# A change to a kernel

A Trainium2 kernel in raw Bass. Each change is traced through the code before it is run; then its result is given, and at the end why.

## The inputs

From the reference program:

~~~python
D_MODEL = 1024
BATCH = 1
SEQ = 1024
DEPTH = 1
RET_HEADS = 4
RET_HD = 64
GDN_HEADS = 4
GDN_HD = 128
HG_HEADS = 4
HG_HD = 64
RET_W = RET_HEADS * RET_HD
GDN_W = GDN_HEADS * GDN_HD
HG_W = HG_HEADS * HG_HD
MIX_W = RET_W + GDN_W + HG_W
CHUNK = 64
CONV_W = 4
ROPE_BASE = 10000.0
N_GROUPS = 4
EXP_PER_GROUP = 8
N_EXPERTS = N_GROUPS * EXP_PER_GROUP
TOP_K = 2
D_EXPERT = 512
MOE_BLOCK = 256
EPS = 1e-6
_SPLITS = (RET_W,) * 4 + (GDN_W,) * 3 + (GDN_HEADS, GDN_HEADS, GDN_W) + (HG_W,) * 4
IN_W = sum(_SPLITS)
_SPLIT_IDX = tuple(int(v) for v in np.cumsum(_SPLITS)[:-1])
kernel_name = 'hybrid_ret_gdn_hgrn2_hmoe'
_drawn_inputs = setup_inputs
def setup_inputs(seed: int = 0) -> dict:
    key = jax.random.key(seed)
    ks = jax.random.split(key, 20)
    f32 = jnp.float32
    def nrm(k, shape, scale):
        return jax.random.normal(k, shape, f32) * scale
    return {
        'x': nrm(ks[0], (BATCH, SEQ, D_MODEL), 1.0),
        'w_in': nrm(ks[1], (DEPTH, D_MODEL, IN_W), D_MODEL ** -0.5),
        'w_out': nrm(ks[2], (DEPTH, MIX_W, D_MODEL), MIX_W ** -0.5),
        'gdn_conv': nrm(ks[3], (DEPTH, CONV_W, 3 * GDN_W), CONV_W ** -0.5),
        'gdn_a_log': jnp.log(jax.random.uniform(ks[4], (DEPTH, GDN_HEADS), f32, 1.0, 16.0)),
        'gdn_dt_bias': nrm(ks[5], (DEPTH, GDN_HEADS), 0.5) - 2.0,
        'ret_norm': 1.0 + nrm(ks[6], (DEPTH, RET_W), 0.02),
        'gdn_norm': 1.0 + nrm(ks[7], (DEPTH, GDN_HD), 0.02),
        'hgrn_norm': 1.0 + nrm(ks[8], (DEPTH, HG_W), 0.02),
        'hgrn_lower_bounds': nrm(ks[9], (DEPTH, HG_W), 0.5),
        'attn_norm': 1.0 + nrm(ks[10], (DEPTH, D_MODEL), 0.02),
        'ffn_norm': 1.0 + nrm(ks[11], (DEPTH, D_MODEL), 0.02),
        'router_group': nrm(ks[12], (DEPTH, D_MODEL, N_GROUPS), D_MODEL ** -0.5),
        'router_expert': nrm(ks[13], (DEPTH, D_MODEL, N_EXPERTS), D_MODEL ** -0.5),
        'w_gate': nrm(ks[14], (DEPTH, N_EXPERTS, D_MODEL, D_EXPERT), D_MODEL ** -0.5),
        'w_up': nrm(ks[15], (DEPTH, N_EXPERTS, D_MODEL, D_EXPERT), D_MODEL ** -0.5),
        'w_down': nrm(ks[16], (DEPTH, N_EXPERTS, D_EXPERT, D_MODEL), D_EXPERT ** -0.5),
        'final_norm': 1.0 + nrm(ks[17], (D_MODEL,), 0.02),
    }
def setup_inputs(seed=0):
    import zlib
    import numpy as np
    out = dict(_drawn_inputs(seed))
    spreads = {}
    factors = {'ret_norm': 16.064,
     'gdn_norm': 13.272,
     'hgrn_norm': 18.575,
     'final_norm': 8.275,
     'ffn_norm': 4.179}
    for name, (base, spread) in spreads.items():
        noise = np.random.default_rng([zlib.crc32(name.encode()), seed]).standard_normal(out[name].shape)
        drawn = base * np.exp(spread * noise) if base else spread * noise
        out[name] = jnp.asarray(drawn.astype(out[name].dtype))
    for name, factor in factors.items():
        out[name] = (out[name] * factor).astype(out[name].dtype)
    return out
~~~

## The kernel

This version passes the check below. Parts that the changes do not touch are left out, as marked.

~~~python
from contextlib import ExitStack
import numpy as np
import concourse.bass as bass
from concourse import mybir
F32 = mybir.dt.float32
I32 = mybir.dt.int32
ALU = mybir.AluOpType
ACT = mybir.ActivationFunctionType
AX = mybir.AxisListType
P = 128
SEQ = 1024
DM = 1024
NT = SEQ // P
KD = DM // P
IN_W = 4104
C_RQ, C_RV, C_RG = 0, 512, 768
C_DQ, C_DA, C_DB, C_DZ = 1024, 2560, 2564, 2568
C_HQ, C_HI, C_HG = 3080, 3592, 3848
GROUPS = ((1024, 384), (1408, 384), (1792, 384), (2176, 384), (3080, 512), (0, 512), (2560, 260), (2820, 260),
          (512, 512), (3592, 512))
NG = len(GROUPS)
NE, NGRP, EPG, DE = 32, 4, 8, 512
KE = DE // P
BLK = 128
NB_MAX = 48
NB_MIN = 16
EPS = 1e-6
BIG = 1e30
LEVELS = 7
RSQRT_MAGIC = float(0x5F3759DF)
RET_GAMMA = [1.0 - 2.0 ** (-5.0 - h) for h in range(4)]
def const_layout():
    at, off = {}, 0
    for name, n in (("ident", 128), ("tri", 128), ("dmat", 512), ("xi", 256), ("zeta", 256), ("rdec", 2),
                    ("pair", 128), ("neg_up", 128), ("pos_low", 128), ("m0neg", 128), ("m0negT", 128),
                    ("lev", 8 * 128), ("ones", 128), ("stri", 128), ("iota", 32), ("biota", NB_MAX), ("pcol", 1),
                    ("c128", 8)):
        at[name] = (off, n)
        off += n
    return at, off
def host_consts():
    at, n = const_layout()
    c = np.zeros((P, n), np.float32)
    def put(name, a):
        o, w = at[name]
        c[:, o:o + w] = np.asarray(a, np.float32).reshape(P, w)
    p, f = np.arange(P)[:, None], np.arange(P)[None, :]
    put("ident", p == f)
    put("tri", p <= f)
    put("stri", p < f)
    put("ones", np.ones((P, P)))
    lg = np.log(np.array(RET_GAMMA))
    d = np.zeros((P, 4, P))
    for h in range(4):
        d[:, h] = np.where(f >= p, np.exp(lg[h] * np.maximum(f - p, 0)), 0) * 0.125
    put("dmat", d[:, [0, 2, 1, 3]])
    xi = np.zeros((P, 2, P))
    dec = np.zeros((P, 2))
    for j in range(2):
        for q in range(2):
            xi[64 * q:64 * q + 64, j] = np.exp(lg[2 * j + q] * (np.arange(P) + 1))[None]
            dec[64 * q:64 * q + 64, j] = np.exp(lg[2 * j + q] * P)
    put("xi", xi)
    put("rdec", dec)
    put("zeta", np.repeat(np.exp(lg[None] * (P - 1 - np.arange(P))[:, None]) * 0.125, 64, axis=1))
    put("pair", (p // 64) == (f // 64))
    put("neg_up", np.where(f >= p, 0, -BIG))
    put("pos_low", np.where(f < p, 0, BIG))
    lev = np.zeros((P, 8, P))
    for l in range(LEVELS):
        m = 2 ** l
        lev[:, l] = (p // (2 * m) == f // (2 * m)) & (p % (2 * m) < m) & (f % (2 * m) >= m)
    lev[:, 7] = p == f
    put("lev", lev)
    put("m0negT", -lev[:, 0])
    put("m0neg", -lev[:, 0].T)
    put("iota", np.broadcast_to(np.arange(32) - 64, (P, 32)))
    put("biota", np.broadcast_to(np.arange(NB_MAX), (P, NB_MAX)))
    put("pcol", np.arange(P))
    put("c128", np.broadcast_to(np.arange(8) * BLK, (P, 8)))
    return c
def host_rotary():
    inv = (np.float32(10000.0) ** (-np.arange(0, 64, 2, dtype=np.float32) / np.float32(64))).astype(np.float32)
    ang = np.arange(SEQ, dtype=np.float32)[:, None] * inv[None]
    cos, sin = np.cos(ang), np.sin(ang)
    return np.concatenate([cos, cos, -sin, sin], axis=1).astype(np.float32)
def bc(ap, n):
    return ap.unsqueeze(ap.ndim).to_broadcast(list(ap.shape) + [n])
def heads(ap, n):
    return ap.unsqueeze(1).to_broadcast([ap.shape[0], n, ap.shape[1]])
def build(nc, a, out, hn_d, h_d, y_d):
    ctx = ExitStack()
    with ctx:
        def sb(name, shape, dt=F32):
            return ctx.enter_context(nc.sbuf_tensor(name, shape, dt))
        sems = {}
        def sem(name):
            if name not in sems:
                sems[name] = ctx.enter_context(nc.semaphore(name))
            return sems[name]
        C_AT, C_N = const_layout()
        cst = sb("cst", [P, C_N])
        def cn(name):
            o, w = C_AT[name]
            return cst[:, o:o + w]
        ident = cn("ident")
        g1c = sb("g1c", [P, KD])
        g2c = sb("g2c", [P, KD])
        gmc = sb("gmc", [P, KD])
        convw = sb("convw", [P, 4, 12])
        abrow = sb("abrow", [P, 8])
        lbc = sb("lbc", [P, 2])
        lbw = sb("lbw", [P, 4, 2])
        wr = sb("wr", [P, KD, 36])
        xin = sb("xin", [P, DM])
        junk = sb("junk", [P, DM])
        hbuf = sb("hbuf", [P, DM])
        sc = sb("sc", [P, 192])
        lg = sb("lg", [P, NT, 36])
        BIG_N = 45400
        big = sb("big", [P, BIG_N])
        used = [0]
        def part(n):
            o = used[0]
            used[0] += n
            assert used[0] <= BIG_N, used[0]
            return big[:, o:o + n]
        def three(ap, x, y):
            return ap.rearrange("p (a b) -> p a b", a=x, b=y)
        wg = [part(KD * max(w for _, w in GROUPS)) for _ in range(2)]
        wout = three(part(KD * DM), KD, DM)
        pj = part(IN_W)
        cb = three(part(12 * 131), 12, 131)
        cy = three(part(1536), 12, 128)
        ce = part(1536)
        xnT = three(part(1024), KD, P)
        gt = part(1024)
        rot = part(512)
        rtab = part(128)
# ... lines 140 to 146 left out
        S = three(part(512), 4, P)
        Dm, Dl, Dg, A, T, U, Zs, khat, khT, kb, kdec, vb, qkm = [three(part(512), 4, P) for _ in range(13)]
# ... lines 149 to 158 left out
        hnb = part(1024)
# ... lines 160 to 165 left out
        wexp = [[three(part(4096), KD, DE), three(part(4096), KD, DE), three(part(4096), KE, DM)] for _ in range(2)]
# ... lines 167 to 175 left out
        gm, m1, m2_, e2, ri = [part(NT) for _ in range(5)]
# ... lines 177 to 200 left out
        ps = [ctx.enter_context(nc.psum_tensor(f"ps{k}", [P, 512], F32)) for k in range(8)]
        def b4(k):
            return ps[k][:, :].rearrange("p (a b) -> p a b", a=4)
        ssx, mx, rx, tx_ = [sc[:, 160 + NT * k:160 + NT * (k + 1)] for k in range(4)]
# ... lines 205 to 212 left out
        w_view = a["w_in"][0].rearrange("(k p) n -> p k n", p=P)
        x_view = a["x"][0].rearrange("(t p) d -> t p d", p=P)
        hn_v = hn_d.rearrange("(t p) d -> t p d", p=P)
        h_v = h_d.rearrange("(t p) d -> t p d", p=P)
        out_v = out[0].rearrange("(t p) d -> t p d", p=P)
        rot_v = a["rotary"].rearrange("(t p) d -> t p d", p=P)
        PER = {"proj_filled": NG, "proj_copied": NG, "x_loaded": 16, "xres_loaded": 16, "rot_loaded": 16,
               "hn_stored": 32, "UT": LEVELS, "Z": LEVELS - 1, "Zs": LEVELS - 1, "dU": LEVELS - 1,
               "dT": LEVELS - 2, "tconv": 3, "cb_in": 3, "cy": 3, "cexp": 3, "cs": 3, "hKQ": 4, "tm": 2,
               "t2": 2, "tx": 2, "hA": 4, "hatt": 4}
        def at(name, i, k=None):
            per = PER.get(name, 1)
            return i * per + (per if k is None else k)
        class Engine:
            def __init__(self, eng, chain, per):
                self.eng, self.chain, self.per, self.c, self.base = eng, chain, per, 0, 0
            def wait(self, name, i, k=None):
                self.eng.wait_ge(sem(name), at(name, i, k))
            def link(self, ins):
                self.c += 1
                ins.then_inc(sem(self.chain), 1)
                self.eng.wait_ge(sem(self.chain), self.base + self.c)
            def start(self, base):
                self.c, self.base = 0, base
            def end(self):
                assert self.c == self.per, (self.chain, self.c)
        N_PARAMS = 16 * 18
        DVE_LINKS, ACT_LINKS = 77, 1
        block = ctx.enter_context(nc.Block())
        @block.sync
        def _(sp):
            loads = [0]
            def ld(dst_, src):
                loads[0] += 16
                sp.dma_start(dst_, src).then_inc(sem("params_loaded"), 16)
            sp.dma_start(xin[:, :], x_view[0]).then_inc(sem("x_loaded"), 16)
            ld(cst[:, :], a["consts"])
            with nc.allow_non_contiguous_dma(reason="small parameter vectors"):
                ld(g1c[:, :], a["attn_norm"][0].rearrange("(k p) -> p k", p=P))
                ld(g2c[:, :], a["ffn_norm"][0].rearrange("(k p) -> p k", p=P))
                ld(gmc[:, 0:2], a["ret_norm"][0].rearrange("(k p) -> p k", p=P))
                gd = a["gdn_norm"][0].rearrange("(p o) -> p o", o=1)
                for h in range(4):
                    ld(gmc[:, 2 + h:3 + h], gd)
                ld(gmc[:, 6:8], a["hgrn_norm"][0].rearrange("(k p) -> p k", p=P))
                ld(lbc[:, :], a["hgrn_lower_bounds"][0].rearrange("(k p) -> p k", p=P))
                for j in range(4):
                    ld(convw[:, j, :], a["gdn_conv"][0, j].rearrange("(k p) -> p k", p=P))
                ld(abrow[:, 0:4], a["gdn_a_log"].to_broadcast([P, 4]))
                ld(abrow[:, 4:8], a["gdn_dt_bias"].to_broadcast([P, 4]))
                ld(wr[:, :, 0:4], a["router_group"][0].rearrange("(k p) n -> p k n", p=P))
            ld(wr[:, :, 4:36], a["router_expert"][0].rearrange("(k p) n -> p k n", p=P))
            assert loads[0] == N_PARAMS, loads[0]
            def load_w(t, n, nxt):
                if nxt or n >= 2:
                    sp.wait_ge(sem("proj_filled"), at("proj_filled", t, n - 1))
                c0, w = GROUPS[n]
                sp.dma_start(three(wg[n % 2][:, 0:KD * w], KD, w), w_view[:, :, c0:c0 + w]) \
                    .then_inc(sem(f"w_in_loaded{n % 2}"), 16)
            def first_expert():
                for m, name in enumerate(("w_gate", "w_up")):
                    sp.dma_start(wexp[0][m], a[name][0, 0].rearrange("(k p) n -> p k n", p=P)) \
                        .then_inc(sem("gu_loaded0"), 16)
            def load_w_out(k0):
                sp.wait_ge(sem("x_sq"), 2)
                sp.dma_start(wout[:, k0:k0 + KD // 2, :],
                             a["w_out"][0].rearrange("(k p) n -> p k n", p=P)[:, k0:k0 + KD // 2, :]) \
                    .then_inc(sem("w_out_loaded"), 16)
            def tile_steps(i, nxt, nxt2, first=False):
                if nxt2:
                    sp.wait_ge(sem("xsc"), i + 2)
                    sp.dma_start(xin[:, :], x_view[i + 2]).then_inc(sem("x_loaded"), 16)
                if nxt:
                    sp.wait_ge(sem("rot"), i + 1)
                    sp.dma_start(rtab, rot_v[i + 1]).then_inc(sem("rot_loaded"), 16)
                sp.wait_ge(sem("hbuf_free"), i + 1)
                sp.dma_start(hbuf[:, :], x_view[i]).then_inc(sem("xres_loaded"), 16)
                if nxt:
                    for n in range(2, NG):
                        load_w(i + 1, n, True)
                        if first and n in (5, 6):
                            load_w_out((n - 5) * KD // 2)
                else:
                    sp.wait_ge(sem("proj_filled"), NG * NT)
                    first_expert()
                    sp.wait_ge(sem("wo"), NT)
                    sp.dma_start(wexp[0][2], a["w_down"][0, 0].rearrange("(k p) n -> p k n", p=P)) \
                        .then_inc(sem("down_loaded0"), 16)
                sp.wait_ge(sem("h_ready"), i + 1)
                sp.dma_start(h_v[i], hbuf[:, :]).then_inc(sem("hn_stored"), 16)
                if nxt2:
                    load_w(i + 2, 0, True)
                sp.wait_ge(sem("hn_ready"), i + 1)
                sp.dma_start(hn_v[i], hnb).then_inc(sem("hn_stored"), 16)
                if nxt2:
                    load_w(i + 2, 1, True)
                sp.wait_ge(sem("hn_stored"), at("hn_stored", i))
                sp.sem_inc(sem("hbuf_free"), 1)
            load_w(0, 0, False)
            load_w(0, 1, False)
            sp.wait_ge(sem("xsc"), 1)
            sp.dma_start(xin[:, :], x_view[1]).then_inc(sem("x_loaded"), 16)
            sp.dma_start(rtab, rot_v[0]).then_inc(sem("rot_loaded"), 16)
            for n in range(2, NG):
                load_w(0, n, False)
                for t in ((1,), (2,), (3,), (4,), (5, 6), (7,), (), ())[n - 2]:
                    sp.dma_start(x_all[:, t, :], x_view[t]).then_inc(sem(f"x_all_loaded{t // 6}"), 16)
            load_w(1, 0, True)
            load_w(1, 1, True)
            sp.sem_inc(sem("hbuf_free"), 1)
            tile_steps(0, True, True, True)
            with sp.Fori(1, NT - 2) as i:
                tile_steps(i, True, True)
            tile_steps(NT - 2, True, False)
            tile_steps(NT - 1, False, False)
            def load_matrix(m, par, e):
                name, rows = (("w_gate", "gu_loaded"), ("w_up", "gu_loaded"), ("w_down", "down_loaded"))[m]
                sp.dma_start(wexp[par][m], a[name][0, e].rearrange("(k p) n -> p k n", p=P)) \
                    .then_inc(sem(f"{rows}{par}"), 16)
            def load_expert(b, par):
                e = sp.value_load(blki[0:1, bass.ds(b, 1)], min_val=0, max_val=NE - 1)
                sp.wait_ge(sem("gu_done"), b - 1)
                load_matrix(0, par, e)
                load_matrix(1, par, e)
                sp.wait_ge(sem("down_done"), b - 1)
                load_matrix(2, par, e)
# ... lines 339 to 345 left out
                load_expert(2 * q, 0)
                load_expert(2 * q + 1, 1)
            sp.wait_ge(sem("slots_ready"), 1)
            sp.dma_start(cm_h, h_d.rearrange("(t p) d -> p t d", p=P)).then_inc(sem("ch_loaded"), 16)
            sp.dma_start(fgain, a["final_norm"].partition_broadcast(P)).then_inc(sem("gain_loaded"), 16)
            for t in range(NT):
                sp.wait_ge(sem("c_out"), t + 1)
# ... lines 353 to 355 left out
        def _(pe):
            t_ = nc.tensor
            E = Engine(pe, "pe_chain", 0)
# ... lines 359 to 366 left out
            def cols(ap, k0, n):
                return [ap[:, k * P:(k + 1) * P] for k in range(k0, k0 + n)]
            def x_transposes(t):
                E.wait("xsc", t)
                transposes(6, cols(junk, 0, 4), "tx")
                transposes(7, cols(junk, 4, 4), "tx")
            def project(t, n, nxt, k0, k1):
                c0, w = GROUPS[n]
                if k0 == 0:
                    if n == 0:
                        E.wait("xnT", t)
                    pe.wait_ge(sem(f"w_in_loaded{n % 2}"), 16 * (t * (NG // 2) + n // 2 + 1))
                    if nxt or n >= 2:
                        E.wait("proj_copied", t, n - 1)
                wv = three(wg[n % 2][:, 0:KD * w], KD, w)
                for k in range(k0, k1):
                    last = t_.matmul(ps[6 + n % 2][:, 0:w], xnT[:, k, :], wv[:, k, :], start=k == 0, stop=k == KD - 1)
                if k1 == KD:
                    last.then_inc(sem("proj_filled"), 1)
            def two_heads_out(bank, qx, Sx, att, v0):
                for j in range(2):
                    t_.matmul(ps[bank][:, j * P:(j + 1) * P], qx[:, j, :], Sx[:, j, :], start=True, stop=False)
                    for q in range(2):
                        c = v0 + P * j + 64 * q
                        t_.matmul(ps[bank][:, j * P + 64 * q:j * P + 64 * q + 64], att[:, 2 * q + j, :],
                                  pj[:, c:c + 64], start=False, stop=q == 1)
            def mixer(i, nxt):
                def group(n, k0=0, k1=KD):
                    if nxt:
                        project(i + 1, n, True, k0, k1)
# ... lines 397 to 417 left out
                t_.matmul(ps[5][:, 0:4], cn("tri"), gcol, start=True, stop=True).then_inc(sem("Gsum"), 1)
# ... lines 419 to 520 left out
                for n in range(2):
                    for k in range(KD):
                        last = t_.matmul(ps[4 + n][:, :], mT[:, k, :], wout[:, k, n * 512:(n + 1) * 512],
                                         start=k == 0, stop=k == KD - 1)
                last.then_inc(sem("wo"), 1)
                group(9, 2, 7)
                E.wait("hn_ready", i)
                transposes(0, cols(hnb, 0, 4), "t2")
                transposes(3, cols(hnb, 4, 4), "t2")
                group(9, 7, 8)
                E.wait("h2T", i)
                for k in range(KD):
                    last = t_.matmul(ps[5][:, 32:68], mT[:, k, :], wr[:, k, :], start=k == 0, stop=k == KD - 1)
                last.then_inc(sem("rt"), 1)
            pe.wait_ge(sem("params_loaded"), N_PARAMS)
            x_transposes(0)
            for n in range(NG):
                project(0, n, False, 0, KD)
            pe.wait_ge(sem("zeroed"), 1)
            with pe.Fori(0, NT - 1) as i:
                mixer(i, True)
            mixer(NT - 1, False)
            pe.wait_ge(sem("picked"), 1)
            t_.matmul(ps[0][:, 0:256], cn("stri"), cnd, start=True, stop=False)
            t_.matmul(ps[0][:, 0:256], cn("ones"), mrun[:, 0:NT, :], start=False, stop=True)
            t_.matmul(ps[1][:, 0:32], cn("ones"), mrun[:, NT, :], start=True, stop=True).then_inc(sem("ranks"), 1)
            for k in range(2 * NT):
                if k % NT == 0:
                    pe.wait_ge(sem("dst_ready"), k // NT + 1)
                last = t_.matmul(ps[2][:, 0:NB_MAX], in_pos[:, k, :], in_blk[:, k, :], start=k == 0,
                                 stop=k == 2 * NT - 1)
# ... lines 552 to 604 left out
            h_block(last_pair * 2 + 1)
            pe.wait_ge(sem("y0_ready"), last_pair * 2 + 2)
            pe.wait_ge(sem("y1_ready"), last_pair * 2 + 2)
            down(last_pair * 2 + 1, last_pair, 1)
        @block.scalar
        def _(act):
            s = nc.scalar
            E = Engine(act, "act_chain", ACT_LINKS)
            def copy_group(t, n):
                c0, w = GROUPS[n]
                E.wait("proj_filled", t, n + 1)
                s.activation(pj[:, c0:c0 + w], ps[6 + n % 2][:, 0:w], ACT.Copy).then_inc(sem("proj_copied"), 1)
            def mixer(i, nxt):
                def group(n):
                    if nxt:
                        copy_group(i + 1, n)
# ... lines 621 to 687 left out
                group(8)
                E.wait("h_ready", i)
                s.activation(hnb, hbuf[:, :], ACT.Square, accum_out=ss2).then_inc(sem("h_sq"), 1)
                group(9)
                E.wait("rt", i)
                s.activation(lg[:, i, :], ps[5][:, 32:68], ACT.Copy).then_inc(sem("logits"), 1)
            E.wait("x_loaded", 0)
            s.activation(x_junk, xin[:, :], ACT.Square, accum_out=ssx[:, 0:1]).then_inc(sem("x_sq"), 1)
            act.wait_ge(sem("params_loaded"), N_PARAMS)
            act.wait_ge(sem("lb_shifted"), 1)
            s.activation(lbt[:, 1, :], lbt[:, 0, :], ACT.Exp)
            s.activation(negA, abrow[:, 0:4], ACT.Exp).then_inc(sem("param_exp"), 1)
            for n in range(NG):
                copy_group(0, n)
                if n in (NG - 3, NG - 2):
                    act.wait_ge(sem(f"x_all_loaded{n - NG + 3}"), (80, 32)[n - NG + 3])
                    for t in ((1, 2, 3, 4, 5), (6, 7))[n - NG + 3]:
                        last = s.activation(x_all[:, t, :], x_all[:, t, :], ACT.Square, accum_out=ssx[:, t:t + 1])
# ... lines 706 to 767 left out
        def _(dve):
            v = nc.vector
            E = Engine(dve, "dve_chain", DVE_LINKS)
            link = E.link
            def tt(o, x, y, op):
                return v.tensor_tensor(o, x, y, op)
            def rsqrt(m, y, tmp, link=link):
                link(v.tensor_scalar(y.bitcast(I32), m.bitcast(I32), -0.5, RSQRT_MAGIC, ALU.mult, ALU.add))
                for step in range(3):
                    link(v.scalar_tensor_tensor(tmp, y, -0.5, y, ALU.mult, ALU.mult))
                    link(tt(tmp, tmp, m, ALU.mult))
                    link(v.scalar_tensor_tensor(y, tmp, 1.5, y, ALU.add, ALU.mult))
            chain = [0]
            def seq(ins):
                chain[0] += 1
                ins.then_inc(sem("route_chain"), 1)
                dve.wait_ge(sem("route_chain"), chain[0])
            def pick(t0, t1):
                n, at_ = t1 - t0, slice(t0, t1)
                dve.wait_ge(sem("logits"), t1)
                def first_of(onehot, values, top, width):
                    io = cn("iota")[:, 0:width]
                    seq(tt(onehot, values, bc(top, width), ALU.is_equal))
                    seq(tt(onehot, onehot, heads(io, n), ALU.mult))
                    seq(v.tensor_reduce(ri[:, at_], onehot, AX.X, ALU.min))
                    seq(tt(onehot, heads(io, n), bc(ri[:, at_], width), ALU.is_equal))
                gl, go = lg[:, at_, 0:NGRP], goh[:, at_, :]
                elt, first, second, both = [x[:, at_, :] for x in (el, oh1, oh2, cnd)]
                seq(v.reduce_max(gm[:, at_], gl, AX.X))
                seq(tt(gex[:, at_, :], gl, bc(gm[:, at_], NGRP), ALU.subtract))
                first_of(go, gl, gm[:, at_], NGRP)
                seq(v.tensor_scalar(go, go, BIG, -BIG, ALU.mult, ALU.add))
                seq(tt(elt.rearrange("p t (g e) -> p t g e", g=NGRP),
                       lg[:, at_, NGRP:].rearrange("p t (g e) -> p t g e", g=NGRP), bc(go, EPG), ALU.add))
                seq(v.reduce_max(m1[:, at_], elt, AX.X))
                first_of(first, elt, m1[:, at_], NE)
                seq(v.scalar_tensor_tensor(elt, first, -BIG, elt, ALU.mult, ALU.add))
                seq(v.reduce_max(m2_[:, at_], elt, AX.X))
                first_of(second, elt, m2_[:, at_], NE)
                seq(tt(e2[:, at_], m2_[:, at_], m1[:, at_], ALU.subtract))
                seq(tt(both, first, second, ALU.add))
            def count_before():
                dve.wait_ge(sem("y_zeroed"), 16 * NT)
                seq(v.memset(mrun[:, 0, :], 0.0))
                for t in range(NT - 1):
                    seq(tt(mrun[:, t + 1, :], mrun[:, t, :], cnd[:, t, :], ALU.add))
            def x_norm(t0, t1):
                link(v.tensor_scalar(mx[:, t0:t1], ssx[:, t0:t1], 1.0 / DM, EPS, ALU.mult, ALU.add))
                rsqrt(mx[:, t0:t1], rx[:, t0:t1], tx_[:, t0:t1])
            def x_scale(t, r):
                E.wait("x_loaded", t)
                v.tensor_scalar(junk[:, :], xin[:, :], r, None, ALU.mult).then_inc(sem("xsc"), 1)
            def x_gain(t):
                E.wait("tx", t)
                tt(xnT[:, 0:4, :], b4(6), bc(g1c[:, 0:4], P), ALU.mult)
                tt(xnT[:, 4:8, :], b4(7), bc(g1c[:, 4:8], P), ALU.mult).then_inc(sem("xnT"), 1)
            def mixer(i, nxt):
                if nxt:
                    x_scale(i + 1, rx[:, bass.ds(i + 1, 1)])
                E.wait("proj_copied", i)
                da = pj[:, C_DA:C_DA + 4]
                link(tt(dxx, da, abrow[:, 4:8], ALU.add))
                v.scalar_tensor_tensor(dax, dxx, -1.0, dxx, ALU.mult, ALU.max).then_inc(sem("dax"), 1)
                E.wait("rot_loaded", i)
                qk = pj[:, 0:512].rearrange("p (h d) -> p h d", h=8)
                ro = rot.rearrange("p (h d) -> p h d", h=8)
# ... lines 834 to 836 left out
                link(tt(rt[:, :, 32:64], qk[:, :, 0:32], heads(rtab[:, 96:128], 8), ALU.mult))
                tt(ro, ro, rt, ALU.add).then_inc(sem("rot"), 1)
                if nxt:
                    x_gain(i + 1)
                cyf = cy.rearrange("p a b -> p (a b)")
                def conv(part_):
                    E.wait("cb_in", i, part_ + 1)
                    for j in range(4):
                        for k in range(4 * part_, 4 * part_ + 4):
                            if j == 0:
                                last = v.tensor_scalar(cy[:, k, :], cb[:, k, 0:P], convw[:, 0, k:k + 1], None,
                                                       ALU.mult)
                            else:
                                last = v.scalar_tensor_tensor(cy[:, k, :], cb[:, k, j:j + P], convw[:, j, k:k + 1],
                                                              cy[:, k, :], ALU.mult, ALU.add)
                        if j < 3:
                            link(last)
                    last.then_inc(sem("cy"), 1)
# ... lines 855 to 1012 left out
                tt(hbuf[:, 0:512], hbuf[:, 0:512], ps[4][:, :], ALU.add)
                tt(hbuf[:, 512:1024], hbuf[:, 512:1024], ps[5][:, :], ALU.add).then_inc(sem("h_ready"), 1)
                E.wait("h_sq", i)
                link(v.tensor_scalar(m2, ss2, 1.0 / DM, EPS, ALU.mult, ALU.add))
                rsqrt(m2, r2, t2)
                v.tensor_scalar(hnb, hbuf[:, :], r2, None, ALU.mult).then_inc(sem("hn_ready"), 1)
                E.wait("t2", i, 1)
                tt(mT[:, 0:4, :], b4(0), bc(g2c[:, 0:4], P), ALU.mult)
                E.wait("t2", i)
                tt(mT[:, 4:8, :], b4(3), bc(g2c[:, 4:8], P), ALU.mult).then_inc(sem("h2T"), 1)
            dve.wait_ge(sem("x_sq"), 1)
            x_norm(0, 1)
            x_scale(0, rx[:, 0:1])
            dve.wait_ge(sem("params_loaded"), N_PARAMS)
            v.tensor_tensor(lbt[:, 0, :], lbc[:, :], lbc[:, :], ALU.subtract).then_inc(sem("lb_shifted"), 1)
            x_gain(0)
            dve.wait_ge(sem("param_exp"), 1)
            link(v.reciprocal(lbt[:, 2, :], lbt[:, 1, :]))
            link(v.tensor_tensor(lbt[:, 3, :], lbt[:, 1, :], lbt[:, 2, :], ALU.mult))
# ... lines 1032 to 1040 left out
            v.memset(S, 0.0).then_inc(sem("zeroed"), 1)
            dve.wait_ge(sem("x_sq"), 2)
            x_norm(1, NT)
            SETUP = E.c
            with dve.Fori(0, NT - 1) as i:
                E.start(i * DVE_LINKS + SETUP)
                mixer(i, True)
                E.end()
            E.start((NT - 1) * DVE_LINKS + SETUP)
            mixer(NT - 1, False)
            pick(NT - 1, NT)
            v.engine_nop().then_inc(sem("r_shift"), 1)
            seq(tt(mrun[:, NT, :], mrun[:, NT - 1, :], cnd[:, NT - 1, :], ALU.add))
            v.engine_nop().then_inc(sem("picked"), 1)
            dve.wait_ge(sem("r_exp"), 1)
            seq(v.reduce_sum(gm, gex, AX.X))
            seq(v.reciprocal(gm, gm))
# ... lines 1058 to 1156 left out
        def _(pool):
            g = nc.gpsimd
            g.memset(zrow, 0.0).then_inc(sem("zeros"), 1)
            pool.wait_ge(sem("zeros"), 1)
            spare = y_d[NB_MIN * BLK:, :].rearrange("(p a) (h c) -> p (a h) c", p=P, c=256)
            rows = spare.shape[1] // NT
            E = Engine(pool, "pool_chain", 1)
            def mixer(i):
                E.wait("rot", i)
                g.tensor_tensor(rkz, rot[:, 256:512], cn("zeta"), ALU.mult)
                E.wait("rqT", i)
                g.tensor_tensor(rqX, rqT[:, 0:2, :], three(cn("xi"), 2, P), ALU.mult).then_inc(sem("rqX"), 1)
                E.wait("gam", i)
                E.wait("khat", i)
                g.tensor_tensor(kdec, khat, bc(ekd, P), ALU.mult)
                E.link(g.tensor_tensor(bG, beta, eG, ALU.mult))
                g.tensor_tensor(kb, khat, bc(bG, P), ALU.mult).then_inc(sem("keys"), 1)
                pool.dma_start(spare[:, bass.ds(i * rows, rows), :], heads(zrow, rows)).then_inc(sem("y_zeroed"), 16)
            with pool.Fori(0, NT) as i:
                E.start(i)
                mixer(i)
                E.end()
            pool.wait_ge(sem("y_zeroed"), 16 * NT)
            pool.wait_ge(sem("slots_ready"), 1)
            pool.wait_ge(sem("hn_stored"), 32 * NT)
            def gather(b, par, first):
                if not first:
                    pool.wait_ge(sem("xt_done"), b - 1)
                g.tensor_copy(idxs[par][:, :], slots[:, bass.ds(b, 1)]).then_inc(sem("idx_ready"), 1)
                pool.wait_ge(sem("idx_ready"), b + 1)
                pool.sem_inc(sem("idx_seen"), 1)
                g.indirect_dma_start(xg[par], None, hn_d, bass.IndirectOffsetOnAxis(ap=idxs[par][:, :], axis=0)) \
# ... lines 1189 to 1208 left out
IN_NAMES = ("x", "w_in", "w_out", "gdn_conv", "gdn_a_log", "gdn_dt_bias", "ret_norm", "gdn_norm", "hgrn_norm",
            "hgrn_lower_bounds", "attn_norm", "ffn_norm", "router_group", "router_expert", "w_gate", "w_up", "w_down",
            "final_norm")
def kernel(**inputs):
# ... lines 1213 to 1216 left out
    nc = _bacc.Bacc("TRN2", target_bir_lowering=False, num_devices=1)
    arrays, aps = {}, {}
    given = {n: _np.ascontiguousarray(inputs[n]) for n in IN_NAMES}
    given["consts"] = host_consts()
    given["rotary"] = host_rotary()
    for name, arr in given.items():
        arrays[f"in_{name}"] = arr
        aps[name] = nc.dram_tensor(f"in_{name}", arr.shape, _mybir.dt.from_np(arr.dtype), kind="ExternalInput").ap()
    out = nc.dram_tensor("out_0", (1, SEQ, DM), F32, kind="ExternalOutput").ap()
    hn_d = nc.dram_tensor("hn_rows", (SEQ, DM), F32, kind="Internal").ap()
    h_d = nc.dram_tensor("h_rows", (SEQ, DM), F32, kind="Internal").ap()
    y_d = nc.dram_tensor("y_rows", (NB_MAX * BLK, DM), F32, kind="Internal").ap()
# ... lines 1229 to 1232 left out
~~~

## The check

Each version is built for the chip and then run in the instruction-level simulator with its race detector on. The run must end, and the outputs must be finite and agree with the reference within bounds. A version can fail by a data race, a semaphore race, a deadlock, NaN or inf, wrong values, a read of memory that it has not written, or a refusal by the build. The simulator fills memory that was never written with NaN and refuses most reads of bytes that still belong to an earlier tile.

## Change 1, to the kernel above

~~~diff
--- before.py
+++ after.py
@@ -19,6 +19,7 @@
 GROUPS = ((1024, 384), (1408, 384), (1792, 384), (2176, 384), (3080, 512), (0, 512), (2560, 260), (2820, 260),
           (512, 512), (3592, 512))
 NG = len(GROUPS)
+KH = 4
 NE, NGRP, EPG, DE = 32, 4, 8, 512
 KE = DE // P
 BLK = 128
@@ -31,14 +32,16 @@
 RET_GAMMA = [1.0 - 2.0 ** (-5.0 - h) for h in range(4)]
 def const_layout():
     at, off = {}, 0
-    for name, n in (("ident", 128), ("tri", 128), ("dmat", 512), ("xi", 256), ("zeta", 256), ("rdec", 2),
+    for name, n in (("ident", 128), ("g1", 8), ("g2", 8), ("gm", 8), ("conv", 48), ("ab", 8), ("lb", 2),
+                    ("wr", 288), ("tri", 128), ("dmat", 512), ("xi", 256), ("zeta", 256), ("rdec", 2),
                     ("pair", 128), ("neg_up", 128), ("pos_low", 128), ("m0neg", 128), ("m0negT", 128),
                     ("lev", 8 * 128), ("ones", 128), ("stri", 128), ("iota", 32), ("biota", NB_MAX), ("pcol", 1),
                     ("c128", 8)):
         at[name] = (off, n)
         off += n
     return at, off
-def host_consts():
+EARLY = 128 + 8 + 8 + 8 + 48 + 8 + 2 + 288
+def host_consts(given):
     at, n = const_layout()
     c = np.zeros((P, n), np.float32)
     def put(name, a):
@@ -78,6 +81,17 @@
     put("biota", np.broadcast_to(np.arange(NB_MAX), (P, NB_MAX)))
     put("pcol", np.arange(P))
     put("c128", np.broadcast_to(np.arange(8) * BLK, (P, 8)))
+    def columns(a):
+        return np.asarray(a).reshape(-1, P).T
+    put("g1", columns(given["attn_norm"][0]))
+    put("g2", columns(given["ffn_norm"][0]))
+    put("gm", np.concatenate([columns(given["ret_norm"][0])] + [columns(given["gdn_norm"][0])] * 4
+                             + [columns(given["hgrn_norm"][0])], axis=1))
+    put("conv", np.concatenate([columns(given["gdn_conv"][0, j]) for j in range(4)], axis=1))
+    put("ab", np.broadcast_to(np.concatenate([given["gdn_a_log"][0], given["gdn_dt_bias"][0]]), (P, 8)))
+    put("lb", columns(given["hgrn_lower_bounds"][0]))
+    routers = np.concatenate([given["router_group"][0], given["router_expert"][0]], axis=1)
+    put("wr", routers.reshape(KD, P, 36).transpose(1, 0, 2))
     return c
 def host_rotary():
     inv = (np.float32(10000.0) ** (-np.arange(0, 64, 2, dtype=np.float32) / np.float32(64))).astype(np.float32)
@@ -104,14 +118,10 @@
             o, w = C_AT[name]
             return cst[:, o:o + w]
         ident = cn("ident")
-        g1c = sb("g1c", [P, KD])
-        g2c = sb("g2c", [P, KD])
-        gmc = sb("gmc", [P, KD])
-        convw = sb("convw", [P, 4, 12])
-        abrow = sb("abrow", [P, 8])
-        lbc = sb("lbc", [P, 2])
+        g1c, g2c, gmc, abrow, lbc = cn("g1"), cn("g2"), cn("gm"), cn("ab"), cn("lb")
+        convw = cn("conv").rearrange("p (j k) -> p j k", j=4)
+        wr = cn("wr").rearrange("p (k n) -> p k n", k=KD)
         lbw = sb("lbw", [P, 4, 2])
-        wr = sb("wr", [P, KD, 36])
         xin = sb("xin", [P, DM])
         junk = sb("junk", [P, DM])
         hbuf = sb("hbuf", [P, DM])
@@ -127,7 +137,7 @@
             return big[:, o:o + n]
         def three(ap, x, y):
             return ap.rearrange("p (a b) -> p a b", a=x, b=y)
-        wg = [part(KD * max(w for _, w in GROUPS)) for _ in range(2)]
+        wg = [part(KH * 512) for _ in range(4)]
         wout = three(part(KD * DM), KD, DM)
         pj = part(IN_W)
         cb = three(part(12 * 131), 12, 131)
@@ -216,7 +226,7 @@
         h_v = h_d.rearrange("(t p) d -> t p d", p=P)
         out_v = out[0].rearrange("(t p) d -> t p d", p=P)
         rot_v = a["rotary"].rearrange("(t p) d -> t p d", p=P)
-        PER = {"proj_filled": NG, "proj_copied": NG, "x_loaded": 16, "xres_loaded": 16, "rot_loaded": 16,
+        PER = {"unit_used": 2 * NG, "proj_copied": NG, "x_loaded": 16, "xres_loaded": 16, "rot_loaded": 16,
                "hn_stored": 32, "UT": LEVELS, "Z": LEVELS - 1, "Zs": LEVELS - 1, "dU": LEVELS - 1,
                "dT": LEVELS - 2, "tconv": 3, "cb_in": 3, "cy": 3, "cexp": 3, "cs": 3, "hKQ": 4, "tm": 2,
                "t2": 2, "tx": 2, "hA": 4, "hatt": 4}
@@ -236,39 +246,24 @@
                 self.c, self.base = 0, base
             def end(self):
                 assert self.c == self.per, (self.chain, self.c)
-        N_PARAMS = 16 * 18
+        def unit(n, half):
+            return (2 * n + half) % 4
+        def units_before(t, n, half):
+            return t * (2 * NG // 4) + (2 * n + half) // 4
         DVE_LINKS, ACT_LINKS = 77, 1
         block = ctx.enter_context(nc.Block())
         @block.sync
         def _(sp):
-            loads = [0]
-            def ld(dst_, src):
-                loads[0] += 16
-                sp.dma_start(dst_, src).then_inc(sem("params_loaded"), 16)
-            sp.dma_start(xin[:, :], x_view[0]).then_inc(sem("x_loaded"), 16)
-            ld(cst[:, :], a["consts"])
-            with nc.allow_non_contiguous_dma(reason="small parameter vectors"):
-                ld(g1c[:, :], a["attn_norm"][0].rearrange("(k p) -> p k", p=P))
-                ld(g2c[:, :], a["ffn_norm"][0].rearrange("(k p) -> p k", p=P))
-                ld(gmc[:, 0:2], a["ret_norm"][0].rearrange("(k p) -> p k", p=P))
-                gd = a["gdn_norm"][0].rearrange("(p o) -> p o", o=1)
-                for h in range(4):
-                    ld(gmc[:, 2 + h:3 + h], gd)
-                ld(gmc[:, 6:8], a["hgrn_norm"][0].rearrange("(k p) -> p k", p=P))
-                ld(lbc[:, :], a["hgrn_lower_bounds"][0].rearrange("(k p) -> p k", p=P))
-                for j in range(4):
-                    ld(convw[:, j, :], a["gdn_conv"][0, j].rearrange("(k p) -> p k", p=P))
-                ld(abrow[:, 0:4], a["gdn_a_log"].to_broadcast([P, 4]))
-                ld(abrow[:, 4:8], a["gdn_dt_bias"].to_broadcast([P, 4]))
-                ld(wr[:, :, 0:4], a["router_group"][0].rearrange("(k p) n -> p k n", p=P))
-            ld(wr[:, :, 4:36], a["router_expert"][0].rearrange("(k p) n -> p k n", p=P))
-            assert loads[0] == N_PARAMS, loads[0]
-            def load_w(t, n, nxt):
-                if nxt or n >= 2:
-                    sp.wait_ge(sem("proj_filled"), at("proj_filled", t, n - 1))
+            sp.dma_start(xin[:, :], x_view[0]).then_inc(sem("x0_loaded"), 16)
+            sp.dma_start(cst[:, 0:EARLY], a["consts"][:, 0:EARLY]).then_inc(sem("early_loaded"), 16)
+            def load_w(t, n, first=False):
                 c0, w = GROUPS[n]
-                sp.dma_start(three(wg[n % 2][:, 0:KD * w], KD, w), w_view[:, :, c0:c0 + w]) \
-                    .then_inc(sem(f"w_in_loaded{n % 2}"), 16)
+                for half in range(2):
+                    if not (first and n < 2):
+                        sp.wait_ge(sem("unit_used"), at("unit_used", t, 2 * n + half - 3))
+                    u = unit(n, half)
+                    sp.dma_start(three(wg[u][:, 0:KH * w], KH, w), w_view[:, KH * half:KH * half + KH, c0:c0 + w]) \
+                        .then_inc(sem(f"w_in_loaded{u}"), 16)
             def first_expert():
                 for m, name in enumerate(("w_gate", "w_up")):
                     sp.dma_start(wexp[0][m], a[name][0, 0].rearrange("(k p) n -> p k n", p=P)) \
@@ -278,53 +273,25 @@
                 sp.dma_start(wout[:, k0:k0 + KD // 2, :],
                              a["w_out"][0].rearrange("(k p) n -> p k n", p=P)[:, k0:k0 + KD // 2, :]) \
                     .then_inc(sem("w_out_loaded"), 16)
-            def tile_steps(i, nxt, nxt2, first=False):
-                if nxt2:
-                    sp.wait_ge(sem("xsc"), i + 2)
-                    sp.dma_start(xin[:, :], x_view[i + 2]).then_inc(sem("x_loaded"), 16)
-                if nxt:
-                    sp.wait_ge(sem("rot"), i + 1)
-                    sp.dma_start(rtab, rot_v[i + 1]).then_inc(sem("rot_loaded"), 16)
-                sp.wait_ge(sem("hbuf_free"), i + 1)
-                sp.dma_start(hbuf[:, :], x_view[i]).then_inc(sem("xres_loaded"), 16)
-                if nxt:
-                    for n in range(2, NG):
-                        load_w(i + 1, n, True)
-                        if first and n in (5, 6):
-                            load_w_out((n - 5) * KD // 2)
-                else:
-                    sp.wait_ge(sem("proj_filled"), NG * NT)
-                    first_expert()
-                    sp.wait_ge(sem("wo"), NT)
-                    sp.dma_start(wexp[0][2], a["w_down"][0, 0].rearrange("(k p) n -> p k n", p=P)) \
-                        .then_inc(sem("down_loaded0"), 16)
-                sp.wait_ge(sem("h_ready"), i + 1)
-                sp.dma_start(h_v[i], hbuf[:, :]).then_inc(sem("hn_stored"), 16)
-                if nxt2:
-                    load_w(i + 2, 0, True)
-                sp.wait_ge(sem("hn_ready"), i + 1)
-                sp.dma_start(hn_v[i], hnb).then_inc(sem("hn_stored"), 16)
-                if nxt2:
-                    load_w(i + 2, 1, True)
-                sp.wait_ge(sem("hn_stored"), at("hn_stored", i))
-                sp.sem_inc(sem("hbuf_free"), 1)
-            load_w(0, 0, False)
-            load_w(0, 1, False)
-            sp.wait_ge(sem("xsc"), 1)
-            sp.dma_start(xin[:, :], x_view[1]).then_inc(sem("x_loaded"), 16)
-            sp.dma_start(rtab, rot_v[0]).then_inc(sem("rot_loaded"), 16)
+            load_w(0, 0, True)
+            load_w(0, 1, True)
+            sp.dma_start(cst[:, EARLY:], a["consts"][:, EARLY:]).then_inc(sem("consts_loaded"), 16)
             for n in range(2, NG):
-                load_w(0, n, False)
+                load_w(0, n)
                 for t in ((1,), (2,), (3,), (4,), (5, 6), (7,), (), ())[n - 2]:
                     sp.dma_start(x_all[:, t, :], x_view[t]).then_inc(sem(f"x_all_loaded{t // 6}"), 16)
-            load_w(1, 0, True)
-            load_w(1, 1, True)
-            sp.sem_inc(sem("hbuf_free"), 1)
-            tile_steps(0, True, True, True)
-            with sp.Fori(1, NT - 2) as i:
-                tile_steps(i, True, True)
-            tile_steps(NT - 2, True, False)
-            tile_steps(NT - 1, False, False)
+            for n in range(NG):
+                load_w(1, n)
+                if n in (5, 6):
+                    load_w_out((n - 5) * KD // 2)
+            with sp.Fori(2, NT) as t:
+                for n in range(NG):
+                    load_w(t, n)
+            sp.wait_ge(sem("unit_used"), 2 * NG * NT)
+            first_expert()
+            sp.wait_ge(sem("wo"), NT)
+            sp.dma_start(wexp[0][2], a["w_down"][0, 0].rearrange("(k p) n -> p k n", p=P)) \
+                .then_inc(sem("down_loaded0"), 16)
             def load_matrix(m, par, e):
                 name, rows = (("w_gate", "gu_loaded"), ("w_up", "gu_loaded"), ("w_down", "down_loaded"))[m]
                 sp.dma_start(wexp[par][m], a[name][0, e].rearrange("(k p) n -> p k n", p=P)) \
@@ -346,6 +313,7 @@
                 load_expert(2 * q, 0)
                 load_expert(2 * q + 1, 1)
             sp.wait_ge(sem("slots_ready"), 1)
+            sp.wait_ge(sem("hn_stored"), 32 * NT)
             sp.dma_start(cm_h, h_d.rearrange("(t p) d -> p t d", p=P)).then_inc(sem("ch_loaded"), 16)
             sp.dma_start(fgain, a["final_norm"].partition_broadcast(P)).then_inc(sem("gain_loaded"), 16)
             for t in range(NT):
@@ -375,14 +343,18 @@
                 if k0 == 0:
                     if n == 0:
                         E.wait("xnT", t)
-                    pe.wait_ge(sem(f"w_in_loaded{n % 2}"), 16 * (t * (NG // 2) + n // 2 + 1))
                     if nxt or n >= 2:
                         E.wait("proj_copied", t, n - 1)
-                wv = three(wg[n % 2][:, 0:KD * w], KD, w)
                 for k in range(k0, k1):
-                    last = t_.matmul(ps[6 + n % 2][:, 0:w], xnT[:, k, :], wv[:, k, :], start=k == 0, stop=k == KD - 1)
-                if k1 == KD:
-                    last.then_inc(sem("proj_filled"), 1)
+                    half = k // KH
+                    u = unit(n, half)
+                    if k % KH == 0:
+                        pe.wait_ge(sem(f"w_in_loaded{u}"), 16 * (units_before(t, n, half) + 1))
+                    wv = three(wg[u][:, 0:KH * w], KH, w)
+                    last = t_.matmul(ps[6 + n % 2][:, 0:w], xnT[:, k, :], wv[:, k % KH, :], start=k == 0,
+                                     stop=k == KD - 1)
+                    if k % KH == KH - 1:
+                        last.then_inc(sem("unit_used"), 1)
             def two_heads_out(bank, qx, Sx, att, v0):
                 for j in range(2):
                     t_.matmul(ps[bank][:, j * P:(j + 1) * P], qx[:, j, :], Sx[:, j, :], start=True, stop=False)
@@ -532,11 +504,12 @@
                 for k in range(KD):
                     last = t_.matmul(ps[5][:, 32:68], mT[:, k, :], wr[:, k, :], start=k == 0, stop=k == KD - 1)
                 last.then_inc(sem("rt"), 1)
-            pe.wait_ge(sem("params_loaded"), N_PARAMS)
+            pe.wait_ge(sem("early_loaded"), 16)
             x_transposes(0)
             for n in range(NG):
                 project(0, n, False, 0, KD)
             pe.wait_ge(sem("zeroed"), 1)
+            pe.wait_ge(sem("consts_loaded"), 16)
             with pe.Fori(0, NT - 1) as i:
                 mixer(i, True)
             mixer(NT - 1, False)
@@ -612,7 +585,7 @@
             E = Engine(act, "act_chain", ACT_LINKS)
             def copy_group(t, n):
                 c0, w = GROUPS[n]
-                E.wait("proj_filled", t, n + 1)
+                E.wait("unit_used", t, 2 * n + 2)
                 s.activation(pj[:, c0:c0 + w], ps[6 + n % 2][:, 0:w], ACT.Copy).then_inc(sem("proj_copied"), 1)
             def mixer(i, nxt):
                 def group(n):
@@ -691,9 +664,9 @@
                 group(9)
                 E.wait("rt", i)
                 s.activation(lg[:, i, :], ps[5][:, 32:68], ACT.Copy).then_inc(sem("logits"), 1)
-            E.wait("x_loaded", 0)
+            act.wait_ge(sem("x0_loaded"), 16)
             s.activation(x_junk, xin[:, :], ACT.Square, accum_out=ssx[:, 0:1]).then_inc(sem("x_sq"), 1)
-            act.wait_ge(sem("params_loaded"), N_PARAMS)
+            act.wait_ge(sem("early_loaded"), 16)
             act.wait_ge(sem("lb_shifted"), 1)
             s.activation(lbt[:, 1, :], lbt[:, 0, :], ACT.Exp)
             s.activation(negA, abrow[:, 0:4], ACT.Exp).then_inc(sem("param_exp"), 1)
@@ -814,16 +787,15 @@
             def x_norm(t0, t1):
                 link(v.tensor_scalar(mx[:, t0:t1], ssx[:, t0:t1], 1.0 / DM, EPS, ALU.mult, ALU.add))
                 rsqrt(mx[:, t0:t1], rx[:, t0:t1], tx_[:, t0:t1])
-            def x_scale(t, r):
-                E.wait("x_loaded", t)
+            def x_scale(t, r, first=False):
+                if not first:
+                    dve.wait_ge(sem("x_loaded"), t * 16)
                 v.tensor_scalar(junk[:, :], xin[:, :], r, None, ALU.mult).then_inc(sem("xsc"), 1)
             def x_gain(t):
                 E.wait("tx", t)
                 tt(xnT[:, 0:4, :], b4(6), bc(g1c[:, 0:4], P), ALU.mult)
                 tt(xnT[:, 4:8, :], b4(7), bc(g1c[:, 4:8], P), ALU.mult).then_inc(sem("xnT"), 1)
-            def mixer(i, nxt):
-                if nxt:
-                    x_scale(i + 1, rx[:, bass.ds(i + 1, 1)])
+            def mixer(i, nxt, nxt2):
                 E.wait("proj_copied", i)
                 da = pj[:, C_DA:C_DA + 4]
                 link(tt(dxx, da, abrow[:, 4:8], ALU.add))
@@ -838,6 +810,8 @@
                 tt(ro, ro, rt, ALU.add).then_inc(sem("rot"), 1)
                 if nxt:
                     x_gain(i + 1)
+                if nxt2:
+                    x_scale(i + 2, rx[:, bass.ds(i + 2, 1)])
                 cyf = cy.rearrange("p a b -> p (a b)")
                 def conv(part_):
                     E.wait("cb_in", i, part_ + 1)
@@ -1022,8 +996,8 @@
                 tt(mT[:, 4:8, :], b4(3), bc(g2c[:, 4:8], P), ALU.mult).then_inc(sem("h2T"), 1)
             dve.wait_ge(sem("x_sq"), 1)
             x_norm(0, 1)
-            x_scale(0, rx[:, 0:1])
-            dve.wait_ge(sem("params_loaded"), N_PARAMS)
+            x_scale(0, rx[:, 0:1], True)
+            dve.wait_ge(sem("early_loaded"), 16)
             v.tensor_tensor(lbt[:, 0, :], lbc[:, :], lbc[:, :], ALU.subtract).then_inc(sem("lb_shifted"), 1)
             x_gain(0)
             dve.wait_ge(sem("param_exp"), 1)
@@ -1041,13 +1015,16 @@
             v.memset(S, 0.0).then_inc(sem("zeroed"), 1)
             dve.wait_ge(sem("x_sq"), 2)
             x_norm(1, NT)
+            x_scale(1, rx[:, 1:2])
+            dve.wait_ge(sem("consts_loaded"), 16)
             SETUP = E.c
-            with dve.Fori(0, NT - 1) as i:
+            with dve.Fori(0, NT - 2) as i:
                 E.start(i * DVE_LINKS + SETUP)
-                mixer(i, True)
+                mixer(i, True, True)
                 E.end()
-            E.start((NT - 1) * DVE_LINKS + SETUP)
-            mixer(NT - 1, False)
+            for i in range(NT - 2, NT):
+                E.start(i * DVE_LINKS + SETUP)
+                mixer(i, i < NT - 1, False)
             pick(NT - 1, NT)
             v.engine_nop().then_inc(sem("r_shift"), 1)
             seq(tt(mrun[:, NT, :], mrun[:, NT - 1, :], cnd[:, NT - 1, :], ALU.add))
@@ -1161,20 +1138,47 @@
             spare = y_d[NB_MIN * BLK:, :].rearrange("(p a) (h c) -> p (a h) c", p=P, c=256)
             rows = spare.shape[1] // NT
             E = Engine(pool, "pool_chain", 1)
-            def mixer(i):
+            def mixer(i, nxt, nxt2):
+                if nxt2:
+                    pool.wait_ge(sem("xsc"), i + 2)
+                    pool.sem_inc(sem("pool_gate"), 1)
+                    pool.dma_start(xin[:, :], x_view[i + 2]).then_inc(sem("x_loaded"), 16)
                 E.wait("rot", i)
+                pool.sem_inc(sem("pool_gate"), 1)
+                if nxt:
+                    pool.dma_start(rtab, rot_v[i + 1]).then_inc(sem("rot_loaded"), 16)
                 g.tensor_tensor(rkz, rot[:, 256:512], cn("zeta"), ALU.mult)
                 E.wait("rqT", i)
                 g.tensor_tensor(rqX, rqT[:, 0:2, :], three(cn("xi"), 2, P), ALU.mult).then_inc(sem("rqX"), 1)
+                pool.wait_ge(sem("hbuf_free"), i + 1)
+                pool.sem_inc(sem("pool_gate"), 1)
+                pool.dma_start(hbuf[:, :], x_view[i]).then_inc(sem("xres_loaded"), 16)
                 E.wait("gam", i)
                 E.wait("khat", i)
                 g.tensor_tensor(kdec, khat, bc(ekd, P), ALU.mult)
                 E.link(g.tensor_tensor(bG, beta, eG, ALU.mult))
                 g.tensor_tensor(kb, khat, bc(bG, P), ALU.mult).then_inc(sem("keys"), 1)
                 pool.dma_start(spare[:, bass.ds(i * rows, rows), :], heads(zrow, rows)).then_inc(sem("y_zeroed"), 16)
-            with pool.Fori(0, NT) as i:
+                E.wait("h_ready", i)
+                pool.sem_inc(sem("pool_gate"), 1)
+                pool.dma_start(h_v[i], hbuf[:, :]).then_inc(sem("hn_stored"), 16)
+                E.wait("hn_ready", i)
+                pool.sem_inc(sem("pool_gate"), 1)
+                pool.dma_start(hn_v[i], hnb).then_inc(sem("hn_stored"), 16)
+                E.wait("hn_stored", i)
+                pool.sem_inc(sem("hbuf_free"), 1)
+            pool.wait_ge(sem("xsc"), 1)
+            pool.dma_start(xin[:, :], x_view[1]).then_inc(sem("x_loaded"), 16)
+            pool.dma_start(rtab, rot_v[0]).then_inc(sem("rot_loaded"), 16)
+            pool.wait_ge(sem("consts_loaded"), 16)
+            pool.sem_inc(sem("hbuf_free"), 1)
+            with pool.Fori(0, NT - 2) as i:
                 E.start(i)
-                mixer(i)
+                mixer(i, True, True)
+                E.end()
+            for i in range(NT - 2, NT):
+                E.start(i)
+                mixer(i, i < NT - 1, False)
                 E.end()
             pool.wait_ge(sem("y_zeroed"), 16 * NT)
             pool.wait_ge(sem("slots_ready"), 1)
@@ -1217,7 +1221,7 @@
     nc = _bacc.Bacc("TRN2", target_bir_lowering=False, num_devices=1)
     arrays, aps = {}, {}
     given = {n: _np.ascontiguousarray(inputs[n]) for n in IN_NAMES}
-    given["consts"] = host_consts()
+    given["consts"] = host_consts(given)
     given["rotary"] = host_rotary()
     for name, arr in given.items():
         arrays[f"in_{name}"] = arr
~~~

### Trace

1. Hunks in order.
- `KH = 4` is added. `const_layout` gains seven early fields, and `host_consts(given)` fills them.
- Separate tiles `g1c … wr` become views of `cst`. `wg` becomes four parts of `KH * 512`.
- `PER` swaps `proj_filled` for `unit_used` (20 per tile). `unit` and `units_before` are new.
- SP keeps the first x tile, constants in two pieces, weights by halves, `wout`, and the experts. Its `tile_steps` goes. An `hn_stored` wait is added before `cm_h`.
- PE waits per half and increments `unit_used`. ACT waits on `unit_used`, `x0_loaded` and `early_loaded`.
- DVE scales tile `i + 2` after gaining tile `i + 1`, writing `junk`. Loop bounds change.
- Pool takes over the loads of `xin`, `rtab` and `hbuf` and the stores to `h_v` and `hn_v`.

2. Constants. `EARLY` = 128+8+8+8+48+8+2+288 = 498, exactly the first eight fields through `wr`. `cst` grows by 370 floats. The removed tiles held 8+8+8+48+8+2+288 = 370, so space is even. Contents: `columns(a)` gives element `k*128+p` at [p, k], as `"(k p) -> p k"` did. `gm` is 2+4+2 columns. `conv` concatenates j outermost, matching `"p (j k) -> p j k"`. `wr` becomes [128, 8, 36] with groups in 0:4 and experts in 4:36. The values match.

3. Is a late constant read before `consts_loaded`? PE's transposes need `ident`, and `x_gain(0)` needs `g1c`; both are early. PE waits `consts_loaded` before `mixer`, DVE before its loop, Pool before its loop. ACT waits only `early_loaded`, and its printed setup reads `abrow`. DVE setup lines 1032 to 1040 and ACT's mixer are left out and not guessed at. Every printed use is covered.

4. Weight slots. Load number L = 20t + 2n + half goes to slot `(2 * n + half) % 4`; 20 is a multiple of 4, so L % 4 is the slot and does not depend on t. The earlier tenant is L−4, and the wait is `at("unit_used", t, 2 * n + half - 3)` = L−3 units, which includes unit L−4.
- t=0, n=0 and 1: slots 0 to 3, no wait, all empty.
- t=0, n=2: waits 1 and 2.
- t=1, n=0: waits 17 and 18, and the prior tenants are numbers 16 and 17.
- t=7, n=9, half 1: waits 156, prior tenant 155.

At n=1, half 1 the argument k is 0, and `per if k is None else k` keeps 0. No slot is overwritten while read.

5. PE's side. `16 * (units_before(t, n, half) + 1)` with `t * 5 + (2n+half)//4`: t=0, n=2, half 0 gives 32, the second load of slot 0; t=1, n=0 gives 96, the sixth; t=7, n=9, half 1 gives slot 3 with 16·(35+4+1) = 640, its fortieth. Could two loads on one slot's semaphore be in flight, so that partial increments mix? Load L+4 is issued only after unit L is used, and unit L waited for its full load. The count is sound, as the Trainium skill's "DMA: Bandwidth & Descriptors" page requires when it says that only the full 16 means all data landed.

6. Partial groups. `group(9, 2, 7)` starts at k=2. The half-0 wait lay at k=0 in an earlier call, and the half-1 wait lies at k=4 inside this one. Half 1 of group n is loaded after 20t+2n−2 units, groups 0 to n−2 complete, so PE never waits on itself. ACT waits `2 * n + 2`, both halves of group n. Matmuls complete in order on PE, as the Trainium skill's "TensorE: Matmul & The Clock Gate" page states, so the last increment covers the bank.

7. `xin` chain. Tile 0 arrives on `x0_loaded`. ACT squares it, and DVE's `x_sq` ≥ 1 covers `x_scale(0)`, which has no wait of its own. Pool waits `xsc` ≥ 1, then loads tile 1, so `x_loaded` = 16. `x_scale(1)` waits 16. Pool `mixer(0)` waits `xsc` ≥ 2 and loads tile 2 to 32; DVE `mixer(0)` waits 32. Pool `mixer(3)` waits 5 and loads tile 5 to 80; DVE `mixer(3)` waits 80. Pool `mixer(5)` loads tile 7 to 112, and DVE `mixer(5)` consumes it. Iterations 6 and 7 load nothing, so the count closes.

8. `junk` now holds the next tile for much longer. Is it overwritten before its transposes, or overwritten under the prior ones? `x_scale(i + 2)` follows `x_gain(i + 1)`, which waits both `tx` increments of tile i+1, so that tile's transposes have finished. In setup `x_gain(0)` precedes `x_scale(1)`. PE's `E.wait("xsc", t)` needs t+1 increments, which is correct. Between mid-tile i and tile i+1 no printed line writes `junk`; the printed ACT squares write `hnb`, `x_junk` and `x_all`. The mixer is partly left out, so this rests on the printed lines.

9. Does the earlier `xsc` let transposes hit banks 6 and 7 too soon? Previously `x_scale(i + 1)` ran before DVE's `E.wait("proj_copied", i)`, so `xsc` never implied that group 9 had been copied. Whatever protects those banks did not come from `xsc`; the position of `x_transposes` in PE's mixer is left out.

10. Pool as DMA issuer: a cycle? Pool `mixer(i)` ends on `hn_stored` for i, which needs `h_ready` and `hn_ready` from DVE. Those may need `rqX`, `keys` and `xres_loaded`, all issued above Pool's `E.wait("h_ready", i)`. DVE `mixer(i)` needs `x_loaded` for i+2, behind `hn_stored(i-1)` and `xsc` ≥ i+2, which DVE `mixer(i-1)` (for i = 0, the setup) has made possible. `rot_loaded`: tile 0 comes before the loop and tile i+1 is issued after `rot` i. No wait points forward.

11. `hbuf` and `hnb`. `hbuf_free` starts at 1; Pool loads `hbuf` at i+1 and increments again only after `hn_stored` reaches 32(i+1), both stores in full. The next `h_ready` needs the next load, so ACT's later Square into `hnb` follows the prior store. The two stores share a semaphore, but only the complete total is awaited.

12. Start-up cycle. SP's `load_w(0, 2)` needs unit 0, which needs `xnT`, `tx`, `early_loaded`; SP sent the last at the beginning. `consts_loaded` is issued after two groups that do not wait. `x_sq` = 2 needs the x_all loads, the last issued after `load_w(0, 7)` has waited 12 units. PE can supply those while ACT copies groups 0 to 6. It closes.

13. Removed SP waits. `first_expert` formerly stood behind `hbuf_free` and `proj_filled`; now it is behind `unit_used` 160. Four parts of 2048 floats equal the old two of 4096, so offsets after `wg` are unchanged. Lines 160 to 165, which place `wexp`, are left out. If `wexp` starts where `wg` does, its gate and up matrices cover 8192 floats, just `wg`, all read by then, and `w_down` falls on `wout`, guarded by `wo`. `cm_h` reads `h_rows` after the new wait of 32·8 = 256, which replaces the order that `tile_steps` gave.

14. DVE links: `x_scale` contains no `link`, so 77 stands. `SETUP` is read after `x_norm(1, NT)`, and iterations 6 and 7 start at `i * DVE_LINKS + SETUP`. Pool keeps one link per tile. The moved DMAs are plain F32 between DRAM and SBUF, legal on the Pool queue.

15. Weighing: no printed line shows an unordered pair, a missing count or a cycle. The riskiest new access is the early write of `junk` for tile i+2; the `tx` wait inside `x_gain(i + 1)` closes it against its visible reader. What remains is the left-out users of `junk`, late constants on ACT, and `wexp` placement. The forecast is a pass.

Verdict before the run: it passes the check (chance of passing: 84 in 100).

### Result

The version passed the check. It also gave the right result on a Trainium2 chip.

## Why change 1 passed

A near version failed with a data race:

~~~text
RaceCondition: Single-core race (core 0)
WRITE(junk) without proper synchronization with prior op WRITE(junk) which is DVE instruction #39, but this WRITE is only synchronized with DVE instructions through #38.
Prior Instruction I-1980 : DVE TensorScalarPtr wait:S[x_loaded]>=16 out=[dt.float32@junk_set:[[1024, 128], [1, 1024]]] in=[dt.float32@xin_set:[[1024, 128], [1, 1024]], dt.float32@sc_set+177:[[192, 128], [1, 1]]] op0=AluOpType.mult reverse0=False op1=AluOpType.bypass reverse1=False apply_transpose=False is_tensor_scalar_addr=False is_scalar_tensor_tensor=False is_tensor_tensor_scan=False negate_second_output=False  update:S[xsc]++1
[cut]
~~~

From that version to this one:

~~~diff
--- before.py
+++ after.py
@@ -797,6 +797,4 @@
                 tt(xnT[:, 4:8, :], b4(7), bc(g1c[:, 4:8], P), ALU.mult).then_inc(sem("xnT"), 1)
             def mixer(i, nxt, nxt2):
-                if nxt:
-                    x_scale(i + 1, rx[:, bass.ds(i + 1, 1)])
                 E.wait("proj_copied", i)
                 da = pj[:, C_DA:C_DA + 4]
~~~

The riskiest place is `junk`, now written a tile earlier. In this version `x_scale` writes `junk` with no direct wait on an earlier DVE write. `E.wait("tx", t)` in `x_gain` orders two writes: PE's transposes of a tile wait on `xsc`, which the earlier write increments, so `tx` returning shows that write complete and its reader finished. Setup runs `x_gain(0)` between `x_scale(0)` and `x_scale(1)`; each `mixer` runs `x_gain(i + 1)` before `x_scale(i + 2)`.

The near version also kept `x_scale(i + 1, ...)` at the top of `mixer`. The message's prior write, I-1980, waits `x_loaded` >= 16 and reads `sc_set+177`, which is `rx[:, 1:2]`: setup's `x_scale(1)`. The second writer is not named in the printed part, but the kept line is the only difference between the two versions, and at i = 0 it is the next printed write of `junk`: it scales tile 1 again. It would wait only `x_loaded` >= 16, with no `tx` between. The deciding rule is the message's: a second DVE write to the same bytes must be synchronised with the first, even when both are on DVE. In the kernel before the change the same top line was safe, because `x_gain(i)` had run since the previous write.

The same line would also raise `xsc` twice for tile 1.

The trace in hindsight. The forecast was right. Steps 7, 8 and 15 decided it: step 8's ordering, "which waits both `tx` increments of tile i+1", rests on the kind of wait that the near run lacks between setup's `x_scale(1)` and the kept line. Step 8 argues from the transposes that read `junk`; the same wait also orders the two DVE writes, the pair the checker reports, which the trace does not mention. The pass settles, for the simulator, the doubts about left-out users of `junk`, late constants on ACT and the placement of `wexp`; the chip run gave the right result on its own account. Steps 3, 8, 9 and 13 rested partly on left-out lines.

To carry over. When a DVE write to a single buffer is moved earlier in a software pipeline, list every write to the same bytes in order, setup included, and check that between each two stands something, here the `tx` wait, that proves the earlier write finished and was read, even when both are on DVE.
